# A change to a kernel

A Trainium2 kernel in raw Bass. Each change is traced through the code before it is run; then its result is given, and at the end why.

## The inputs

From the reference program:

~~~python
D_MODEL = 1024
BATCH = 1
SEQ = 256
DEPTH = 2
DEC_BATCH = 1
DEC_SEQ = 256
PAST_LEN = 128
N_EVEN = (DEPTH + 1) // 2
N_ODD = DEPTH // 2
EPS = 1e-6
SSD_HEADS = 16
SSD_HEAD_DIM = 64
SSD_INNER = SSD_HEADS * SSD_HEAD_DIM
SSD_GROUPS = 2
SSD_HPG = SSD_HEADS // SSD_GROUPS
SSD_STATE = 128
SSD_CONV = 3
SSD_CHUNK = 128
SSD_CONV_DIM = SSD_INNER + 2 * SSD_GROUPS * SSD_STATE
MLA_HEADS = 8
MLA_Q_LORA = 256
MLA_KV_LORA = 128
MLA_NOPE = 128
MLA_ROPE = 64
MLA_V = 128
MLA_QBLOCK = 128
ROPE_THETA = 10000.0
EVEN_IN = SSD_INNER + SSD_CONV_DIM + 2 * SSD_HEADS + MLA_Q_LORA + MLA_KV_LORA + MLA_ROPE
EVEN_MIX = SSD_INNER + MLA_HEADS * MLA_V
GLA_HEADS = 4
GLA_KEY = D_MODEL // 2
GLA_VAL = D_MODEL
GLA_HK = GLA_KEY // GLA_HEADS
GLA_HV = GLA_VAL // GLA_HEADS
GLA_GATE_RANK = 16
GLA_GATE_NORM = 16.0
GLA_CHUNK = 64
ODD_IN = 2 * GLA_KEY + 2 * GLA_VAL + 2 * GLA_GATE_RANK
D_FF = 2816
FFN_CONV = 3
kernel_name = 'hybrid_ssd_mla_gla_encoder'
~~~

The reference program's inputs, by name, type and shape:

~~~text
x_prompt: float32 [1, 256, 1024]
x_sample: float32 [1, 256, 1024]
hyb_w_in: float32 [1, 1024, 3040]
ssd_conv_w: float32 [1, 3, 1536]
ssd_conv_b: float32 [1, 1536]
ssd_a_log: float32 [1, 2, 16]
ssd_dt_bias: float32 [1, 2, 16]
ssd_d: float32 [1, 16]
ssd_norm_w: float32 [1, 1024]
mla_q_norm_w: float32 [1, 256]
mla_w_qb: float32 [1, 256, 1536]
mla_kv_norm_w: float32 [1, 128]
mla_w_kvb: float32 [1, 128, 2048]
hyb_w_out: float32 [1, 2048, 1024]
gla_w_in: float32 [1, 1024, 3104]
gla_w_gk2: float32 [1, 2, 16, 512]
gla_b_gk: float32 [1, 2, 512]
gla_norm_w: float32 [1, 256]
gla_w_out: float32 [1, 1024, 1024]
ffn_w_in: float32 [2, 1024, 5632]
ffn_conv_w: float32 [2, 3, 5632]
ffn_conv_b: float32 [2, 5632]
ffn_w_out: float32 [2, 2816, 1024]
norm_w: float32 [2, 4, 1024]
~~~

## The kernel

This version passes the check below. Parts that the changes do not touch are left out, as marked.

~~~python
from contextlib import ExitStack
import concourse.bass as bass
import numpy as np
from concourse import mybir
F32, F32R = mybir.dt.float32, mybir.dt.float32r
ACT, ALU, AX = mybir.ActivationFunctionType, mybir.AluOpType, mybir.AxisListType
P = 128
D = 1024
KD = D // P
SEQ, NREQ = 256, 2
T = SEQ * NREQ
NBLK = T // P
# ... lines 13 to 15 left out
QLORA, NOPE, ROPE, MHEADS = 256, 128, 64, 8
QSCALE = float(NOPE + ROPE) ** -0.5
GLA_HEADS, CH = 4, 64
# ... lines 19 to 21 left out
FF = 2816 // P
FOUT_PARTS = (8, 7, 7)
STREAM = [("hin", 24, (KD,)), ("mla", 8, (6, 4)), ("hout", 16, (KD,)), ("fin0", 2 * FF, (KD,)), ("fout0", 24, FOUT_PARTS),
          ("gin", 25, (KD,)), ("gout", 8, (KD,)), ("fin1", 2 * FF, (KD,)), ("fout1", 24, FOUT_PARTS)]
BASE, BLOCKS, _at = {}, [], 0
for _n, _c, _k in STREAM:
    BASE[_n] = _at
    _at += _c
# ... lines 30 to 35 stand in the diff
    had, seen = {s: s - 2 * SLOTS for s in range(SLOTS)}, [0] * MORE_SLOTS
    slot, after, loads, split_at = [], [], [], {}
    for f in range(TOTAL):
        first = [lo for lo, _ in WIDE if f in (lo, lo + 1)]
        if first:
            s, last = SLOTS + f - first[0], first[0] - 4
        else:
            wide = any(lo <= f < hi for lo, hi in WIDE)
# ... lines 44 to 55 left out
GROUP = {0: 4, 1: 3, 2: 4}
OUT = {0: ("hout", 2), 1: ("fout0", 3), 2: ("gout", 1), 3: ("fout1", 3)}
# ... lines 58 to 63 stand in the diff
               ("kvn", 1), ("bgk", 8), ("glan", 2), ("fw0", 132), ("fw1", 132), ("fb0", 44), ("fb1", 44), ("eps", 1)]:
    PCOLS[_n] = _at
    _at += _c
NPARAM = _at
# ... lines 68 to 70 left out
def build_program(nc, x_in, w_stream, w_gk, params, consts, rope, glac, out):
    ctx = ExitStack()
    with ctx:
        sems = {}
        def sem(name):
            if name not in sems:
                sems[name] = ctx.enter_context(nc.semaphore(name))
            return sems[name]
        def sb(name, cols, dtype=F32, stack=ctx, parts=P):
            return stack.enter_context(nc.sbuf_tensor(name, [parts, cols], dtype))
        xres = sb("xres", KD * T)
        raw, wlo, whi = [], [], []
# ... lines 83 to 100 left out
        par = sb("par", NPARAM)
        ident = sb("ident", P)
        ones = sb("ones", SEQ)
        small = sb("small", 16)
        with ExitStack() as s:
            xw_hi = sb("xw_hi", KD * T, F32R, s)
            xw_lo = sb("xw_lo", KD * T, F32R, s)
# ... lines 108 to 117 left out
        with ExitStack() as s:
# ... lines 119 to 122 left out
            cosin = sb("cosin", 2 * T, F32, s)
# ... lines 124 to 169 left out
        with ExitStack() as s:
# ... lines 171 to 175 left out
            with ExitStack() as q:
                with ExitStack() as q2:
                    wgk = sb("wgk", 2 * 4 * P, F32, q2)
# ... lines 179 to 196 left out
                gmask = sb("gmask", T + CH, F32, q)
                tri = sb("tri", 2 * P, F32, q)
# ... lines 199 to 204 left out
        bank = [ctx.enter_context(nc.psum_tensor(f"bank{i}", [P, T], F32)) for i in range(8)]
        def ck(t, c, n=1):
            return t[:, bass.ds(c * T, n * T)]
        def ckr(t, c, r, n=1):
            return t[:].rearrange("p (c r s) -> p c r s", r=NREQ, s=SEQ)[:, c:c + n, r]
        def of_request(t, r, n=SEQ):
            return t[:, r * n:(r + 1) * n]
        def prm(name, c=0):
            return par[:, bass.ds(PCOLS[name] + c, 1)]
# ... lines 214 to 232 left out
        raw_in = [sem(f"raw_in{i}") for i in range(MORE_SLOTS)]
        w_hi, w_lo, mm = sem("w_hi"), sem("w_lo"), sem("mm_block")
# ... lines 235 to 237 left out
        def load(sp, f):
            name, u, k0, kts = BLOCKS[f]
            if f in (WIDE[0][0], WIDE[0][0] + 1):
                sp.wait_ge(sem("mla_o"), MHEADS)
            elif f in (WIDE[1][0], WIDE[1][0] + 1):
                sp.wait_ge(sem("gla_s"), 2 * GLA_HEADS)
            elif f >= SLOTS:
                sp.wait_ge(mm, AFTER[f] + 1)
            sp.dma_start(raw[SLOT[f]][:, 0:kts * P], w_stream[name][u][:, k0 * P:(k0 + kts) * P]).then_inc(
                raw_in[SLOT[f]], 16)
        def hi(act, f):
            s, n = SLOT[f], BLOCKS[f][3] * P
            act.wait_ge(raw_in[s], LOADS[f] * 16)
# ... lines 251 to 257 stand in the diff
            for f in SPLIT_AT.get(at, ()):
                hi(act, f)
        def los(pool, at):
            for f in SPLIT_AT.get(at, ()):
                lo(pool, nc.gpsimd, f)
        def three(f, out_ap, ah, al, w, start, stop):
            s = SLOT[f]
            wh, wl = whi[s][:, w * P:(w + 1) * P], wlo[s][:, w * P:(w + 1) * P]
            first = nc.tensor.matmul(out_ap, wh, ah, start=start, stop=False)
            nc.tensor.matmul(out_ap, wh, al, start=False, stop=False)
            return first, nc.tensor.matmul(out_ap, wl, ah, start=False, stop=stop)
        def product(pe, f, out_ap, a_hi, a_lo, kts=None, k0=0, w0=0, start=True, stop=True, by_chunk=None, r=None,
# ... lines 270 to 276 stand in the diff
                if r is None:
                    ah, al = ck(a_hi, k0 + k), ck(a_lo, k0 + k)
                else:
                    ah, al = ckr(a_hi, k0 + k, r)[:, 0], ckr(a_lo, k0 + k, r)[:, 0]
                first, last = three(f, out_ap, ah, al, w0 + k, start and k == 0, stop and k == kts - 1)
                if frees_last and k == 0:
                    first.then_inc(mm, 1)
                if beside and done + k + 1 in beside:
                    beside[done + k + 1]()
            if last_of_block:
                last.then_inc(mm, 1)
            return last
        def m_norm(k):
            return (k // 2) * 32 + (k % 2) * 16 + 8
        def x_norm(k):
            return ((k + 1) // 2) * 32 + ((k + 1) % 2) * 16
# ... lines 293 to 304 left out
        def pe_out(pe, k, a_of_block, first_by_chunk=None, first_beside=None, banks_free=None):
            name, per = OUT[k]
            base = BASE[name]
            for c in range(GROUPED.get(k, 0), EARLY[k]):
# ... lines 309 to 314 left out
                for b in range(per):
                    src_hi, src_lo, k0, ready = a_of_block(b)
# ... lines 317 to 322 left out
            for r in range(NREQ):
                done = 0
                for c in LATE[k]:
# ... lines 326 to 329 left out
                    for b in range(per):
                        f = base + c * per + b
                        src_hi, src_lo, k0, ready = a_of_block(b)
                        last = product(pe, f, late_bank(k, c, r), src_hi, src_lo, k0=k0, r=r,
                                       start=b == 0, stop=b == per - 1, wait=r == 0, last_of_block=r == 1, done=done,
# ... lines 335 to 361 left out
        def pe_group(pe, k, name, banks):
            base = BASE[name]
            for r in range(NREQ):
                for c in range(KD):
# ... lines 366 to 372 stand in the diff
                            last.then_inc(mm, 1)
                    if r == 0 and c == 0:
# ... lines 375 to 377 left out
        def pe_res_sums(pe, k):
            pe.wait_ge(sem("res_red"), of("res_red", k) + NREQ)
            for b in range(NBLK):
                last = nc.tensor.matmul(bank[7][:, 4 + b:5 + b], sqacc[:, b * P:(b + 1) * P], ones[:, 0:1],
# ... lines 382 to 387 left out
        def act_out(act, k, m_tile, between=None):
            name, per = OUT[k]
            base = BASE[name]
            for c in range(EARLY[k]):
# ... lines 392 to 394 left out
                act.wait_ge(mm, base + (c + 1) * per)
# ... lines 396 to 399 left out
                nc.scalar.activation(ck(m_tile, c), obank(k, c)[:], ACT.Copy,
                                     scale=prm("norm", m_norm(k) + c)).then_inc(sem("out_m"), 1)
            his(act, base + EARLY[k] * per)
            nc.scalar.activation(small[:, k + 1:k + 2], prm("eps"), ACT.Sqrt)
            def late(r):
                for i, c in enumerate(LATE[k]):
                    if r == 0:
                        act.wait_ge(sem("out_late"), of("out_late", k) + i + 1)
                    else:
                        act.wait_ge(mm, base + (c + 1) * per)
                    nc.scalar.activation(of_request(cbuf[2 + i], r), late_bank(k, c, r),
                                         ACT.Square).then_inc(sem("out_lsq"), 1)
                    nc.scalar.activation(ckr(m_tile, c, r)[:, 0], late_bank(k, c, r), ACT.Copy,
                                         scale=prm("norm", m_norm(k) + c)).then_inc(sem("out_m"), 1)
# ... lines 414 to 435 left out
        def act_res_high(act, k, r, c0, c1):
            for c in range(c0, c1):
                act.wait_ge(sem("res_x"), of("res_x", k) + r * PAIRS + c // 2 + 1)
                nc.scalar.activation(ckr(xw_hi, c, r)[:, 0], ckr(xres, c, r)[:, 0], ACT.Copy,
                                     scale=prm("norm", x_norm(k) + c)).then_inc(sem("res_hi"), 1)
# ... lines 441 to 444 left out
        def act_res_rstd(act, k, at):
            act.wait_ge(sem("res_ss"), of("res_ss", k) + 1)
            nc.scalar.activation(small[:, 12:16], bank[7][:, 4:8], ACT.Sqrt, bias=prm("eps"),
                                 scale=1.0 / D).then_inc(sem("res_sd"), 1)
# ... lines 449 to 480 left out
        def dve_res(dve, k, m_tile):
# ... lines 482 to 485 left out
            def scale(r, i):
# ... lines 487 to 493 left out
            def last(i):
# ... lines 495 to 499 left out
                dve.wait_ge(sem("res_t"), of("res_t", k) + PAIRS + i + 1)
                x = ckr(xres, 2 * i, 1, 2)
                nc.vector.tensor_tensor(x, x, at, ALU.add).then_inc(sem("res_x"), 1)
            def add(r, i):
                dve.wait_ge(sem("res_t"), of("res_t", k) + r * PAIRS + i + 1)
                x = ckr(xres, 2 * i, r, 2)
                nc.vector.tensor_tensor(x, x, ckr(m_tile, 2 * i, r, 2), ALU.add).then_inc(sem("res_x"), 1)
            reciprocals(0)
            for r in range(NREQ):
# ... lines 509 to 513 left out
                for i in range(PAIRS):
# ... lines 515 to 517 left out
                    if i < PAIRS - 1 and k < 3:
                        scale(r, i + 1)
# ... lines 520 to 524 left out
        def dve_res_low(dve, k, r, c):
            dve.wait_ge(sem("res_hi"), of("res_hi", k) + r * KD + c + 1)
            nc.vector.scalar_tensor_tensor(out=ckr(xw_lo, c, r)[:, 0], in0=ckr(xres, c, r)[:, 0],
# ... lines 528 to 534 stand in the diff
            nc.vector.tensor_tensor(wgk_r[low, :], wgk[low, :], wgk_r[low, :].bitcast(F32), ALU.subtract).then_inc(
                sem("gate_w"), 1)
        def dve_res_rstd(dve, k, sqx):
            for r in range(NREQ):
                dve.wait_ge(sem("res_sq"), of("res_sq", k) + (r + 1) * PAIRS)
                nc.vector.tensor_reduce(of_request(sqacc, r),
                                        sqx[:].rearrange("p (c r s) -> p r s c", c=KD, r=NREQ)[:, r], AX.X,
                                        ALU.add).then_inc(sem("res_red"), 1)
            dve.wait_ge(sem("res_sd"), of("res_sd", k) + 1)
            nc.vector.reciprocal(small[:, 12:16], small[:, 12:16]).then_inc(sem("res_rs"), 1)
# ... lines 545 to 579 stand in the diff
                                           scalar=prm(w, of), in1=req(dst[:])[:, :, 1:SEQ], op0=ALU.mult,
                                           op1=ALU.add).then_inc(sem(taps), 1)
            dve.wait_ge(sem(taps), 2 * count + 1)
            nc.vector.scalar_tensor_tensor(out=req(dst[:])[:, :, 0:SEQ - 1], in0=req(src[:])[:, :, 1:SEQ],
                                           scalar=prm(w, of + 2 * n), in1=req(dst[:])[:, :, 0:SEQ - 1], op0=ALU.mult,
# ... lines 585 to 598 left out
        def act_fin(act, l):
            base = BASE[f"fin{l}"]
            for t in range(FF):
                for u in range(2):
# ... lines 603 to 605 left out
                    nc.scalar.activation(cbuf[u][:], ubuf[u][:], ACT.Identity, bias=prm(f"fb{l}", u * FF + t),
                                         scale=prm(f"fw{l}", 2 * FF + u * FF + t)).then_inc(sem("fin_mid"), 1)
# ... lines 608 to 616 left out
                nc.scalar.activation(ck(g_hi, t), cbuf[3][:], ACT.Copy).then_inc(sem("fin_hi"), 1)
        def dve_fin(dve, l):
            base = BASE[f"fin{l}"]
            def low(t):
                dve.wait_ge(sem("fin_hi"), of("fin_hi", l) + t + 1)
                nc.vector.tensor_tensor(ck(g_lo, t), cbuf[3][:], ck(g_hi, t).bitcast(F32), ALU.subtract).then_inc(
                    sem("fin_lo"), 1)
            for t in range(FF):
                for u in range(2):
                    j = 2 * t + u
                    dve.wait_ge(mm, base + j + 1)
# ... lines 628 to 652 left out
        def pe_hin(pe):
            base = BASE["hin"]
            pe_start(pe, [hbank(j) for j in range(3)])
            def block(j):
                if j == 22:
                    pe.wait_ge(sem("cb_set"), NBLK)
                elif j == 23:
                    pe.wait_ge(sem("hin_u"), 22)
                elif 5 <= j <= 20:
                    pe.wait_ge(sem("hin_u"), j - 2)
                product(pe, base + j, hbank(j)[:], xw_hi, xw_lo,
                        beside={1: lambda: pe_res_sums(pe, -1), 6: lambda: pe_res_spread(pe, -1)} if j == 3 else None)
# ... lines 665 to 671 stand in the diff
            for j in range(2 * SIDE, 24):
                block(j)
# ... lines 674 to 681 left out
        def act_hin(act):
            base = BASE["hin"]
            def conv(t, ft):
                for u in range(2):
# ... lines 686 to 689 left out
                    nc.scalar.activation(cbuf[u][:], ubuf[u][:], ACT.Identity, bias=prm("cb", c),
                                         scale=prm("cw", 12 + c)).then_inc(sem("hin_mid"), 1)
# ... lines 692 to 728 left out
            for j in range(2 * Z0, 24):
                gate(j)
                i = j - TURN0
                if 0 <= i < NBLK:
                    act.wait_ge(sem("xs_T"), 2 * i + 1)
                    nc.scalar.activation(xtok[0][:, i * T:(i + 1) * T], bank[4][:],
                                         ACT.Copy).then_inc(sem("xtok_act"), 1)
# ... lines 736 to 738 left out
        def dve_hin(dve):
            base = BASE["hin"]
            for j in range(4):
                dve.wait_ge(mm, base + j + 1)
# ... lines 743 to 745 left out
            def first(u):
                dve.wait_ge(mm, base + 2 * CONV0 + u + 1)
                scaled(dve, ubuf[u][:], hbank(2 * CONV0 + u)).then_inc(sem("hin_u"), 1)
            dve_dt(dve, first)
            def conv(t, ft):
                for u in range(2):
                    c = 2 * t + u - 4
                    if c >= 2:
                        dve.wait_ge(mm, base + 2 * t + u + 1)
# ... lines 755 to 757 left out
                    c = 2 * t + u - 4
                    dve_taps(dve, ubuf[u], cbuf[u], "cw", 12, c, "hin_mid", "hin_taps", c)
# ... lines 760 to 766 stand in the diff
                dve.wait_ge(mm, base + j + 1)
                if j < 2 * Z0 + 2:
# ... lines 769 to 794 left out
        def act_dt(act):
            act.wait_ge(sem("hin_u"), 1)
            nc.scalar.activation(cbuf[2][0:64, :], mq[0:64, 0:T], ACT.Abs,
                                 bias=prm("dtb")[0:64]).then_inc(sem("dt_act"), 1)
            act.wait_ge(sem("dt_act"), 1)
            nc.scalar.activation(cbuf[2][0:64, :], cbuf[2][0:64, :], ACT.Exp, scale=-1.0).then_inc(sem("dt_act"), 1)
            nc.scalar.activation(small[0:64, 0:1], prm("alog")[0:64], ACT.Exp).then_inc(sem("dt_act"), 1)
            act.wait_ge(sem("dt_act"), 3)
            nc.scalar.activation(cbuf[3][0:64, :], cbuf[2][0:64, :], ACT.Ln,
                                 bias=ones[0:64, 0:1]).then_inc(sem("dt_act"), 1)
# ... lines 805 to 812 left out
        def sp_reach(sp, c):
# ... lines 814 to 819 left out
            for u in range(2):
                for d in range(2):
                    row, at = 32 * d + 2 * c + u, P * (1 - d)
                    to = req(reach[c % 2][u * HDIM:(u + 1) * HDIM, :])[:, :, at:at + P]
                    sp.dma_start(to, req(gt_rows[row:row + 1, :])[:, :, at:at + P].broadcast_to([HDIM, NREQ, P])).then_inc(
# ... lines 825 to 831 left out
        def dve_dt_first(dve):
            dve.wait_ge(sem("hin_u"), 1)
            nc.vector.tensor_scalar(dt_f, mq[0:64, 0:T], prm("dtb")[0:64], DT_LEAST, ALU.add, ALU.max).then_inc(
                sem("dt_dve"), 1)
        def dve_dt(dve, meanwhile):
# ... lines 837 to 864 left out
            step(nc.vector.tensor_tensor(at_lo[:], a_f, at_both[0:64, :].bitcast(F32), ALU.subtract))
            dve.wait_ge(sem("dt_act"), 5)
            step(nc.vector.tensor_tensor(u_f, cbuf[2][0:64, :], a_f, ALU.subtract))
        def dve_dt_by_token(dve):
            dve.wait_ge(sem("dt_T"), 1)
# ... lines 870 to 876 stand in the diff
            nc.scalar.activation(never_r[:], con("never", 2 * P), ACT.Copy).then_inc(sem("picks"), 1)
        def pe_dt_turn(pe):
# ... lines 879 to 1034 left out
        def act_group_deviation(act):
            for g in range(2):
                act.wait_ge(sem("ssd_ss"), g + 1)
                nc.scalar.activation(group_rstd[g][:], bank[6 + g][:], ACT.Sqrt, bias=prm("eps"),
                                     scale=2.0 / D).then_inc(sem("ssd_sd"), 1)
# ... lines 1040 to 1054 left out
        def pe_spread(pe, n, first=False):
# ... lines 1056 to 1067 left out
        def pe_ssd(pe):
# ... lines 1069 to 1107 left out
            nc.tensor.matmul(bank[6][:], ones[:, 0:P], group_rstd[0][:], start=True, stop=True).then_inc(
# ... lines 1109 to 1113 left out
        def act_mla_deviation(act):
            act.wait_ge(sem("dt_dve"), 12)
            for i, n in enumerate((P, QLORA)):
                act.wait_ge(sem("mla_ss"), i + 1)
                nc.scalar.activation(cbuf[2 + i][:], bank[6 + i][:], ACT.Sqrt, bias=prm("eps"),
                                     scale=1.0 / n).then_inc(sem("mla_sd"), 1)
        def pe_mla_squares(pe):
            pe.wait_ge(sem("mla_sq"), 3)
            sq = [ebuf[i][:] for i in range(3)]
            nc.tensor.matmul(bank[6][:], ones[:, 0:P], sq[0], start=True, stop=True).then_inc(sem("mla_ss"), 1)
            nc.tensor.matmul(bank[7][:], ones[:, 0:P], sq[1], start=True, stop=False)
            nc.tensor.matmul(bank[7][:], ones[:, 0:P], sq[2], start=False, stop=True).then_inc(sem("mla_ss"), 1)
# ... lines 1126 to 1133 left out
        def act_mla_prep(act):
            act.wait_ge(sem("mla_n"), 3)
            act.wait_ge(sem("ssd_y"), 8)
            for i in range(2):
                nc.scalar.activation(ck(qn_hi, i), ck(mq, 2 + i), ACT.Copy, scale=prm("qn", i)).then_inc(
                    sem("mla_hi"), 1)
            act.wait_ge(sem("ssd_y"), 12)
            nc.scalar.activation(ckv_hi[:], ck(mq, 1), ACT.Copy, scale=prm("kvn")).then_inc(sem("mla_hi"), 1)
        def dve_mla_low(dve):
            for i, (dst, src, w) in enumerate(((ck(qn_lo, 0), ck(qn_hi, 0), prm("qn", 0)),
                                               (ck(qn_lo, 1), ck(qn_hi, 1), prm("qn", 1)),
                                               (ckv_lo[:], ckv_hi[:], prm("kvn")))):
                dve.wait_ge(sem("mla_hi"), i + 1)
                nc.vector.scalar_tensor_tensor(out=dst, in0=ck(mq, 1 + (i + 1) % 3), scalar=w, in1=src.bitcast(F32),
                                               op0=ALU.mult, op1=ALU.subtract).then_inc(sem("mla_lo"), 1)
        def pe_mla_prep(pe):
            pe.wait_ge(sem("ssd_both"), HEADS - 1)
# ... lines 1151 to 1157 stand in the diff
                                        ALU.mult).then_inc(sem("mla_kd"), 1)
        def dve_mla_prep(dve):
# ... lines 1160 to 1162 left out
        MLA_FIRST = ("rope", "q0", "k0", "v0", "v1", "q1", "k1")
        MLA_PARTS = ("q0", "k0", "v0", "v1", "rope", "q1", "k1")
# ... lines 1165 to 1172 left out
        def pe_mla(pe):
            base = BASE["mla"]
            def made(i, e):
                return 6 * i + e
            def queries(i, u):
# ... lines 1178 to 1184 stand in the diff
                        wait=False).then_inc(sem("mla_g"), 1)
            def keys(i, u):
                if u:
                    if i:
                        pe.wait_ge(sem("mla_pT_act"), 2 * i - 1)
# ... lines 1190 to 1196 stand in the diff
                        wait=False, frees_last=u == 1).then_inc(sem("mla_g"), 1)
            def by_token(i):
                s = SLOT[base + 2 * i + 1]
                for e in range(2):
# ... lines 1201 to 1204 left out
                    for h in range(2):
# ... lines 1206 to 1208 left out
                        nc.tensor.matmul(o, ckv_hi[:, tok], whi[s][:, 2 * P:4 * P], start=True, stop=False)
                        nc.tensor.matmul(o, ckv_lo[:, tok], whi[s][:, 2 * P:4 * P], start=False, stop=False)
                        last = nc.tensor.matmul(o, ckv_hi[:, tok], wlo[s][:, 2 * P:4 * P], start=False, stop=True)
                    last.then_inc(sem("mla_g"), 1)
            def rope(i):
# ... lines 1214 to 1220 stand in the diff
                        wait=False).then_inc(sem("mla_g"), 1)
            def even_part(i):
                queries(i, 0)
                keys(i, 0)
            def odd_part(i):
                rope(i)
                queries(i, 1)
                keys(i, 1)
            def scores(n):
# ... lines 1230 to 1234 left out
                for r in range(NREQ):
                    keys_of = slice(r * SEQ, (r + 1) * SEQ)
                    for qb in range(2):
                        o = bank[2 + r][:, qb * SEQ:(qb + 1) * SEQ]
                        q = slice(r * SEQ + qb * P, r * SEQ + (qb + 1) * P)
                        first = nc.tensor.matmul(o, qh[u][:, q], kh[u][:, keys_of], start=True, stop=False)
                        if n == 0 and r == 0 and qb == 0:
                            first.then_inc(mm, 1)
# ... lines 1243 to 1367 left out
        def dve_mla(dve):
            def rope(i, u):
# ... lines 1370 to 1385 left out
            def norm(n):
# ... lines 1387 to 1435 left out
        def pe_gin(pe):
# ... lines 1437 to 1457 left out
            for t in range(G0, 12):
# ... lines 1459 to 1468 left out
                                                   ck(gqkv, 8 + half * 4 + c)[:, blk * P:(blk + 1) * P], ident[:])
                    last.then_inc(sem("v_T"), 1)
# ... lines 1471 to 1479 stand in the diff
                if t:
# ... lines 1481 to 1484 left out
                nc.scalar.activation(cbuf[0][:], bank[4][:], ACT.Abs, bias=prm("bgk", t)).then_inc(sem("gate_act"), 1)
                act.wait_ge(sem("gate_act"), 3 * t + 1)
                nc.scalar.activation(cbuf[0][:], cbuf[0][:], ACT.Exp, scale=-1.0).then_inc(sem("gate_act"), 1)
# ... lines 1488 to 1490 left out
                nc.scalar.activation(cbuf[1][:], cbuf[0][:], ACT.Ln, bias=ones[:, 0:1]).then_inc(sem("gate_act"), 1)
# ... lines 1492 to 1494 left out
            nc.scalar.activation(carry[:], carry[:], ACT.Exp, scale=GK_NORM).then_inc(sem("carry_exp"), 1)
            for n in range(4):
                act_gate_exps(act, n)
            for t in range(G0, 12):
                for u in range(2):
# ... lines 1500 to 1503 left out
                    if u == 0:
                        act.wait_ge(sem("v_T"), 2 * (t - G0) + 1)
                        nc.scalar.activation(vtok[:, (t - G0) * D:(t - G0) * D + T], bank[2][:], ACT.Copy).then_inc(
# ... lines 1507 to 1536 left out
        def dve_gin(dve):
            base = BASE["gin"]
            def part(d):
                def body(t, ft):
                    for u in range(2):
                        dve.wait_ge(mm, base + 2 * t + u + 2)
# ... lines 1543 to 1551 left out
                    nc.vector.tensor_tensor(ubuf[0][:], ubuf[0][:], cbuf[1][:], ALU.subtract).then_inc(
                        sem("gate_sub"), 1)
                    dve.wait_ge(sem("gate_sub"), t + 1)
                    nc.vector.tensor_tensor_scan(out=way(d, gl[:, bass.ds(t * T, T)]),
                                                 data0=way(d, gmask[:, d:d + T]), data1=way(d, ubuf[0][:]),
# ... lines 1557 to 1559 left out
            dve.wait_ge(mm, base + 1)
            scaled(dve, lr[:], gbank(0)).then_inc(sem("gin_u"), 1)
            dve.wait_ge(sem("gin_u"), 1)
            nc.vector.tensor_copy(lr_r[:], lr[:]).then_inc(sem("gate_lr"), 1)
            dve.wait_ge(sem("gate_lr"), 1)
# ... lines 1565 to 1572 stand in the diff
            part(1)(G0 - 1, G0 - 1)
            dve.wait_ge(sem("gate_scan"), G0)
            dve_carries(dve)
            for t in range(G0, 12):
                for u in range(2):
                    dve.wait_ge(mm, base + 2 * t + u + 2)
# ... lines 1579 to 1608 left out
        def act_gate_exps(act, n):
# ... lines 1610 to 1616 left out
            nc.scalar.activation(qt[n % 4][:], gl[:, f], ACT.Exp, scale=GK_NORM).then_inc(sem("gla_e"), 1)
            nc.scalar.activation(ek[n % 4][:], gl[:, f], ACT.Exp, scale=-GK_NORM).then_inc(sem("gla_e"), 1)
# ... lines 1619 to 1623 left out
        def dve_keys(dve, n):
# ... lines 1625 to 1633 left out
            if d == 0:
                own = kks(n)[:, :, 0:3 * step].rearrange("p r (c y) -> p r c y", y=step)[:, :, :, 0:CH]
                first, other = 0, 3
            else:
                own = kks(n)[:, :, CH:].rearrange("p r (c y) -> p r c y", y=step)[:, :, :, SEQ:]
                first, other = 1, 0
# ... lines 1640 to 1673 left out
        def pe_gla(pe):
# ... lines 1675 to 1724 left out
            def outs(hd):
# ... lines 1726 to 1732 stand in the diff
                        first, last = three(base + c, bank[c][:], ck(xw_hi, k), ck(xw_lo, k), k, k == 0, k == KD - 1)
                    if hd == GLA_HEADS - 1:
                        last.then_inc(mm, 1)
# ... lines 1736 to 1758 left out
        def act_gla(act):
            def cross_scores(hd, d):
# ... lines 1761 to 1763 left out
                for r in range(NREQ):
                    at = (2 * r + d) * SEQ + (1 - d) * P
                    nc.scalar.activation(att[hd % 2][:, at:at + P],
                                         sbank(d, r)[:, d * SEQ + (1 - d) * P:d * SEQ + (2 - d) * P],
                                         ACT.Copy, scale=QG).then_inc(sem("gla_att_b" if d else "gla_att_f"), 1)
            def outs(hd):
                for w in range(2):
                    act.wait_ge(sem("gla_o"), 2 * hd + w + 1)
                    nc.scalar.activation(ck(gqkv, 8 + 2 * hd + w), bank[5 + w][:], ACT.Copy).then_inc(
# ... lines 1773 to 1777 left out
            def deviation(hd):
                act.wait_ge(sem("gla_ss"), hd + 1)
                at = slice(hd * NBLK, (hd + 1) * NBLK)
                nc.scalar.activation(gsum[:, at], bank[7][:, at], ACT.Sqrt, bias=prm("eps"),
                                     scale=1.0 / (2 * P)).then_inc(sem("gla_sd"), 1)
            def high(hd):
                for c in (2 * hd, 2 * hd + 1):
                    act.wait_ge(sem("gla_fin"), 2 * c + 2)
                    nc.scalar.activation(ck(xw_hi, c), ck(gg, c), ACT.Copy).then_inc(sem("gla_hi"), 1)
# ... lines 1787 to 1815 left out
        def dve_gla(dve):
# ... lines 1817 to 1849 left out
            def low(hd):
                if hd == 1:
                    dve.wait_ge(sem("gla_lo"), 2)
                dve.wait_ge(sem("gla_o"), 2 * hd + 2)
                for c in (2 * hd, 2 * hd + 1):
                    dve.wait_ge(sem("gla_hi"), c + 1)
                    nc.vector.tensor_tensor(ck(xw_lo, c), ck(gg, c), ck(xw_hi, c).bitcast(F32),
                                            ALU.subtract).then_inc(sem("gla_lo"), 1)
# ... lines 1858 to 1882 left out
        def pool_gla(pool):
# ... lines 1884 to 1895 left out
            for c in range(2):
                pool.wait_ge(sem("gla_hi"), c + 1)
                nc.gpsimd.tensor_tensor(ck(xw_lo, c), ck(gg, c), ck(xw_hi, c).bitcast(F32),
                                        ALU.subtract).then_inc(sem("gla_lo"), 1)
            lo(pool, nc.gpsimd, BASE["gout"] + 3)
            squares(3)
            for f in (4, 5):
                lo(pool, nc.gpsimd, BASE["gout"] + f)
# ... lines 1904 to 1916 stand in the diff
                if f == BASE["hin"] + 16:
                    sp_reach(sp, 0)
                    sp_reach(sp, 1)
                if f == REACH_AT:
                    for c in range(2, KD):
                        sp_reach(sp, c)
                load(sp, f)
            for r in range(NREQ):
                for i in range(PAIRS):
                    if r == NREQ - 1 and i == PAIRS - 1:
# ... lines 1927 to 1940 stand in the diff
            act_out(act, 0, m_hyb)
            act_res(act, 0, m_hyb)
# ... lines 1943 to 1948 left out
            act_res(act, 2, m_gla)
            act_fin(act, 1)
# ... lines 1951 to 1958 stand in the diff
            pool_hin(pool)
            pool_ssd(pool)
# ... lines 1961 to 1968 left out
            pool_out(pool, 3)
            m, x = (ckr(t, KD - 2, 1, 2) for t in (m_ffn, xres))
# ... lines 1971 to 1983 stand in the diff
            dve_hin(dve)
# ... lines 1985 to 1998 left out
        def _(pe):
# ... lines 2000 to 2019 left out
def _layout(i):
# ... lines 2021 to 2029 left out
    sample["hin"] = _tiles(i["hyb_w_in"][0], cols)
    qb, kvb = i["mla_w_qb"][0], i["mla_w_kvb"][0]
    queries, keys = [], []
    for h in range(0, MHEADS, 2):
        q_at, kv_at = h * (NOPE + ROPE), h * 2 * P
        nope = [q_at + a(P), q_at + NOPE + ROPE + a(P)]
        rope = np.concatenate([q_at + NOPE + a(ROPE), q_at + 2 * NOPE + ROPE + a(ROPE)])
# ... lines 2037 to 2050 left out
    wgk = np.zeros((P, 2, 4 * P), f32)
# ... lines 2052 to 2055 left out
    par = np.zeros((P, NPARAM), f32)
# ... lines 2057 to 2077 left out
def _constants():
# ... lines 2079 to 2094 left out
    gmask = np.tile((np.arange(T + CH) % CH != 0).astype(f32), (P, 1))
    return cst, np.concatenate(table, 1), np.concatenate([gmask, f32(QG) * up, f32(QG) * up.T], 1)
def kernel(**inputs):
# ... lines 2098 to 2101 left out
    cst, rope, glac = _constants()
# ... lines 2103 to 2113 left out
~~~

## The check

Each version is built for the chip and then run in the instruction-level simulator with its race detector on. The run must end, and the outputs must be finite and agree with the reference within bounds. A version can fail by a data race, a semaphore race, a deadlock, NaN or inf, wrong values, a read of memory that it has not written, or a refusal by the build. The simulator fills memory that was never written with NaN and refuses most reads of bytes that still belong to an earlier tile. The race detector takes semaphore waits and drains, with what follows from them, as order. Queue order serves between TensorE's matmuls and transposes, except in the row-tile case below; on another engine it does not order a compute instruction's write after an earlier compute instruction's read, whatever the distance. It also counts as data races, when nothing orders them, two engines on one PSUM bank and 32-partition quadrant, reads included; two matmuls from different row tiles of one tiling mode into one bank and quadrant; and two Pool instructions in which different Q7 cores both read or both write the same 16 partitions, the cores being counted from each operand's start partition. A wait on an engine's compute instruction covers its earlier compute instructions. Most reads of SBUF or PSUM bytes last written under another tensor's name are refused, padding included.

## Change 1, to the kernel above

~~~diff
--- before.py
+++ after.py
@@ -30,6 +30,8 @@
     BLOCKS += [(_n, _u // len(_k), sum(_k[:_u % len(_k)]), _k[_u % len(_k)]) for _u in range(_c)]
 TOTAL = _at
 SLOTS, MORE_SLOTS = 4, 6
+PIECES, FIRST = ((0, 2), (2, 4), (4, 8)), 2
+HALVES = ((0, 4), (4, 8))
 SLOT_AT = FF * T * 2 + 640
 WIDE = [(BASE["hout"] + 4, BASE["gin"] + 9), (BASE["gout"] + 3, TOTAL)]
 def _slots():
@@ -58,6 +60,7 @@
 PAIRS = KD // 2
 TURN = {0: 2, 1: 3, 2: 2, 3: 4}
 GROUPED = {2: 4}
+WARM = 4
 PCOLS = {}
 _at = 0
 for _n, _c in [("norm", 64), ("cw", 36), ("cb", 12), ("dtb", 1), ("alog", 1), ("dskip", 8), ("ssdn", 8), ("qn", 2),
@@ -251,7 +254,7 @@
             nc.scalar.activation(whi[s][:, 0:n], raw[s][:, 0:n], ACT.Copy).then_inc(w_hi, 1)
         def lo(eng, engine, f):
             s, n = SLOT[f], BLOCKS[f][3] * P
-            eng.wait_ge(w_hi, f + 1)
+            eng.wait_ge(w_hi, f + 1 - FIRST)
             engine.tensor_tensor(wlo[s][:, 0:n], raw[s][:, 0:n], whi[s][:, 0:n].bitcast(F32),
                                  ALU.subtract).then_inc(w_lo, 1)
         def his(act, at):
@@ -270,7 +273,7 @@
                     last_of_block=True, wait=True, frees_last=False, beside=None, done=0):
             kts = BLOCKS[f][3] if kts is None else kts
             if wait:
-                pe.wait_ge(w_lo, f + 1)
+                pe.wait_ge(w_lo, f + 1 - FIRST)
             for k in range(kts):
                 if by_chunk is not None:
                     pe.wait_ge(sem(by_chunk[0]), by_chunk[1] + k0 + k + 1)
@@ -366,7 +369,7 @@
                     pe.wait_ge(sem("res_lo"), of("res_lo", k) + r * KD + c + 1)
                     for j in range(GROUP[k]):
                         if r == 0 and c == 0:
-                            pe.wait_ge(w_lo, base + j + 1)
+                            pe.wait_ge(w_lo, base + j + 1 - FIRST)
                         first, last = three(base + j, of_request(banks[j], r), ckr(xw_hi, c, r)[:, 0],
                                             ckr(xw_lo, c, r)[:, 0], c, c == 0, c == KD - 1)
                         if r == 1 and c == KD - 1:
@@ -528,7 +531,7 @@
                                            scalar=prm("norm", x_norm(k) + c), in1=ckr(xw_hi, c, r)[:, 0].bitcast(F32),
                                            op0=ALU.mult, op1=ALU.subtract).then_inc(sem("res_lo"), 1)
         def dve_gate_weights(dve):
-            dve.wait_ge(sem("wgk_in"), 16)
+            dve.wait_ge(sem("gla_in"), 48)
             nc.vector.tensor_copy(wgk_r[:], wgk[:]).then_inc(sem("gate_w"), 1)
             dve.wait_ge(sem("gate_w"), 1)
             low = slice(64, 96)
@@ -545,35 +548,80 @@
             if k == 1:
                 dve_gate_weights(dve)
             dve.wait_ge(sem("res_rstd"), of("res_rstd", k) + 1)
+        def piece(t, q, of=PIECES):
+            return t[:, of[q][0] * P:of[q][1] * P]
+        def load_piece(eng, q):
+            eng.dma_start(piece(raw[0], q), piece(w_stream["hin"][0], q)).then_inc(
+                sem(f"w0_in{q}") if q else raw_in[0], 16)
+        def load_x(sp, i):
+            r, c = i // PAIRS, 2 * (i % PAIRS)
+            at = (r * KD + c) * SEQ
+            sp.dma_start(ckr(xres, c, r, 2), x_in[:, at:at + 2 * SEQ].rearrange("p (c s) -> p c s", s=SEQ)).then_inc(
+                sem(f"x_in{i}"), 16)
         def act_start(act):
-            hi(act, 0)
+            def high(r, c):
+                if c % 2 == 0:
+                    act.wait_ge(sem(f"x_in{r * PAIRS + c // 2}"), 16)
+                nc.scalar.activation(ckr(xw_hi, c, r)[:, 0], ckr(xres, c, r)[:, 0], ACT.Copy,
+                                     scale=prm("norm", x_norm(-1) + c)).then_inc(sem("res_hi"), 1)
+            def first_high(q):
+                act.wait_ge(sem(f"w0_in{q}") if q else raw_in[0], 16)
+                nc.scalar.activation(piece(whi[0], q), piece(raw[0], q), ACT.Copy).then_inc(sem("w0_hi"), 1)
+            first_high(0)
+            act.wait_ge(sem("norm_in"), 16)
+            high(0, 0)
+            high(0, 1)
+            first_high(1)
+            for c in range(2, KD):
+                high(0, c)
+            for c in range(KD):
+                high(1, c)
             act.wait_ge(sem("par_in"), 16)
-            for r in range(NREQ):
-                for c in range(KD):
-                    if c % 2 == 0:
-                        act.wait_ge(sem(f"x_in{r * PAIRS + c // 2}"), 16)
-                    nc.scalar.activation(ckr(xw_hi, c, r)[:, 0], ckr(xres, c, r)[:, 0], ACT.Copy,
-                                         scale=prm("norm", x_norm(-1) + c)).then_inc(sem("res_hi"), 1)
-            hi(act, 1)
             hi(act, 2)
             for r in range(NREQ):
                 act_res_squares(act, -1, r, zbuf)
         def pool_start(pool):
-            pool.wait_ge(w_lo, 2)
+            def low(f, q, of=PIECES):
+                nc.gpsimd.tensor_tensor(piece(wlo[f], q, of), piece(raw[f], q, of), piece(whi[f], q, of).bitcast(F32),
+                                        ALU.subtract).then_inc(sem("first_lo"), 1)
+            pool.wait_ge(sem("w0_hi"), 2)
+            low(0, 1)
+            pool.wait_ge(sem("w0_in2"), 16)
+            nc.gpsimd.tensor_copy(piece(whi[0], 2), piece(raw[0], 2)).then_inc(sem("first_hi"), 1)
+            pool.wait_ge(sem("first_hi"), 1)
+            low(0, 2)
+            pool.wait_ge(raw_in[1], 16)
+            nc.gpsimd.tensor_copy(whi[1][:], raw[1][:]).then_inc(sem("first_hi"), 1)
+            pool.wait_ge(sem("first_hi"), 2)
+            for h in range(2):
+                low(1, h, HALVES)
             lo(pool, nc.gpsimd, 2)
         def dve_start(dve):
-            lo(dve, nc.vector, 0)
+            dve.wait_ge(sem("w0_hi"), 1)
+            nc.vector.tensor_tensor(piece(wlo[0], 0), piece(raw[0], 0), piece(whi[0], 0).bitcast(F32),
+                                    ALU.subtract).then_inc(sem("dve_first"), 1)
             for r in range(NREQ):
                 for c in range(KD):
                     dve_res_low(dve, -1, r, c)
-            lo(dve, nc.vector, 1)
         def pe_start(pe, banks):
             pe.wait_ge(sem("ones_set"), 1)
+            for _ in range(WARM):
+                nc.tensor.matmul(bank[7][:, 0:SEQ], ones[:, 0:P], ones[:], start=True, stop=True)
             for r in range(NREQ):
-                product(pe, 0, of_request(banks[0], r), xw_hi, xw_lo, r=r, wait=r == 0, last_of_block=r == 1,
-                        by_chunk=("res_lo", r * KD))
-            for j in (1, 2):
-                product(pe, j, banks[j][:], xw_hi, xw_lo)
+                for c in range(KD):
+                    if r == 0 and c == 0:
+                        pe.wait_ge(sem("dve_first"), 2)
+                    elif r == 0 and c in (2, 4):
+                        pe.wait_ge(sem("first_lo"), c // 2)
+                    pe.wait_ge(sem("res_lo"), r * KD + c + 1)
+                    first, last = three(0, of_request(banks[0], r), ckr(xw_hi, c, r)[:, 0], ckr(xw_lo, c, r)[:, 0], c,
+                                        c == 0, c == KD - 1)
+            last.then_inc(mm, 1)
+            for h in range(2):
+                pe.wait_ge(sem("first_lo"), h + 3)
+                product(pe, 1, banks[1][:], xw_hi, xw_lo, kts=KD // 2, k0=h * KD // 2, w0=h * KD // 2, start=h == 0,
+                        stop=h == 1, last_of_block=h == 1, wait=False)
+            product(pe, 2, banks[2][:], xw_hi, xw_lo)
         def dve_taps(dve, src, dst, w, n, of, center, taps, count):
             dve.wait_ge(sem(center), count + 1)
             nc.vector.scalar_tensor_tensor(out=req(dst[:])[:, :, 1:SEQ], in0=req(src[:])[:, :, 0:SEQ - 1],
@@ -665,7 +713,7 @@
             for j in range(3, 2 * SIDE):
                 if j == 4:
                     pe.wait_ge(sem("ident_in"), 16)
-                    pe.wait_ge(sem("cst_in"), 16)
+                    pe.wait_ge(sem("cst_in"), 32)
                 block(j)
             pe_dt_turn(pe)
             pe_mla_squares(pe)
@@ -760,7 +808,7 @@
             turns(dve, CONV0, SIDE, conv)
             dve_dt_by_token(dve)
             turns(dve, SIDE, Z0, conv)
-            dve.wait_ge(sem("cst_in"), 16)
+            dve.wait_ge(sem("cst_in"), 32)
             dve.wait_ge(sem("ident_in"), 16)
             for j in range(2 * Z0, 24):
                 u = j % 2
@@ -870,7 +918,7 @@
             nc.vector.tensor_copy(cols[:], bank[2][:]).then_inc(sem("dt_dve"), 1)
         def act_picks(act):
             act.wait_ge(sem("ident_in"), 16)
-            act.wait_ge(sem("cst_in"), 16)
+            act.wait_ge(sem("cst_in"), 32)
             for h in (slice(0, 64), slice(64, 128)):
                 nc.scalar.activation(ident_r[h, :], ident[h, h], ACT.Copy).then_inc(sem("picks"), 1)
             nc.scalar.activation(eye_r[:], ident[:], ACT.Copy).then_inc(sem("picks"), 1)
@@ -1151,7 +1199,6 @@
             nc.tensor.matmul(bank[2][:], con("seldup"), ck(mq, 0), start=True, stop=True)
             nc.tensor.matmul(bank[3][:], con("selrot"), ck(mq, 0), start=True, stop=True).then_inc(sem("mla_kr"), 1)
         def dve_mla_rotated(dve):
-            dve.wait_ge(sem("rope_in"), 16)
             dve.wait_ge(sem("mla_kr"), 1)
             for i in range(2):
                 nc.vector.tensor_tensor(kr_part[i][:], bank[2 + i][:], cosin[:, i * T:(i + 1) * T],
@@ -1178,7 +1225,7 @@
                 if u:
                     pe.wait_ge(sem("mla_act"), made(i, 4 if i else 2))
                 elif i:
-                    pe.wait_ge(w_lo, base + 2 * i + 1)
+                    pe.wait_ge(w_lo, base + 2 * i + 1 - FIRST)
                     pe.wait_ge(sem("mla_act"), made(i, 0))
                     pe.wait_ge(sem("mla_qr"), 4 * i)
                 product(pe, base + 2 * i, bank[u][:], qn_hi, qn_lo, kts=2, w0=2 * u, last_of_block=False,
@@ -1190,7 +1237,7 @@
                     else:
                         pe.wait_ge(sem("mla_act"), made(0, 3))
                 else:
-                    pe.wait_ge(w_lo, base + 2 * i + 2)
+                    pe.wait_ge(w_lo, base + 2 * i + 2 - FIRST)
                     if i:
                         pe.wait_ge(sem("mla_act"), made(i, -1))
                 product(pe, base + 2 * i + 1, k_bank(i, u)[:], ckv_hi, ckv_lo, kts=1, w0=u, last_of_block=False,
@@ -1214,7 +1261,7 @@
                 if i:
                     pe.wait_ge(sem("mla_act"), made(i, 3))
                 else:
-                    pe.wait_ge(w_lo, base + 1)
+                    pe.wait_ge(w_lo, base + 1 - FIRST)
                     pe.wait_ge(sem("mla_lo"), 3)
                     pe.wait_ge(sem("ssd_y"), 13)
                 product(pe, base + 2 * i, rope_bank(i)[:], qn_hi, qn_lo, kts=2, w0=4, last_of_block=False,
@@ -1471,9 +1518,9 @@
                 block(2 + 2 * t)
         def act_gla_loads(act):
             act.wait_ge(sem("out_m"), of("out_m", 2))
-            act.dma_start(wgk[:], w_gk).then_inc(sem("wgk_in"), 16)
-            act.dma_start(gmask[:], glac[:, 0:T + CH]).then_inc(sem("gmask_in"), 16)
-            act.dma_start(tri[:], glac[:, T + CH:T + CH + 2 * P]).then_inc(sem("tri_in"), 16)
+            act.dma_start(wgk[:], w_gk).then_inc(sem("gla_in"), 16)
+            act.dma_start(gmask[:], glac[:, 0:T + CH]).then_inc(sem("gla_in"), 16)
+            act.dma_start(tri[:], glac[:, T + CH:T + CH + 2 * P]).then_inc(sem("gla_in"), 16)
         def act_gin(act):
             base = BASE["gin"]
             def body(t, ft):
@@ -1565,8 +1612,6 @@
             low = slice(32, 64)
             nc.vector.tensor_tensor(lr_r[low, :], lr[low, :], lr_r[low, :].bitcast(F32), ALU.subtract).then_inc(
                 sem("gate_lr"), 1)
-            dve.wait_ge(sem("gmask_in"), 16)
-            dve.wait_ge(sem("tri_in"), 16)
             part(0)(0, 0)
             turns(dve, 1, 4, part(0))
             turns(dve, 4, G0 - 1, part(1))
@@ -1726,7 +1771,7 @@
                 base = BASE["gout"]
                 for c in range(GROUPED[2]):
                     if hd == 0:
-                        pe.wait_ge(w_lo, base + c + 1)
+                        pe.wait_ge(w_lo, base + c + 1 - FIRST)
                     for k in (2 * hd, 2 * hd + 1):
                         if c == 0:
                             pe.wait_ge(sem("gla_lo"), k + 1)
@@ -1904,13 +1949,16 @@
         block = ctx.enter_context(nc.Block())
         @block.sync
         def _(sp):
-            load(sp, 0)
-            for r in range(NREQ):
-                for i in range(PAIRS):
-                    at = (r * KD + 2 * i) * SEQ
-                    sp.dma_start(ckr(xres, 2 * i, r, 2), x_in[:, at:at + 2 * SEQ].rearrange(
-                        "p (c s) -> p c s", s=SEQ)).then_inc(sem(f"x_in{r * PAIRS + i}"), 16)
+            load_x(sp, 0)
+            load_x(sp, 1)
+            load_piece(sp, 2)
+            load_x(sp, 2)
+            load_x(sp, 3)
             load(sp, 1)
+            load_x(sp, 4)
+            sp.dma_start(par[:, 64:], params[:, 64:]).then_inc(sem("par_in"), 16)
+            for i in range(5, 8):
+                load_x(sp, i)
             load(sp, 2)
             sp.dma_start(ident[:], consts[:, 0:P]).then_inc(sem("ident_in"), 16)
             for f in range(3, TOTAL):
@@ -1927,14 +1975,15 @@
                         break
                     sp.wait_ge(sem("res_x"), of("res_x", 3) + r * PAIRS + i + 1)
                     sp.dma_start(ckr(out, 2 * i, r, 2), ckr(xres, 2 * i, r, 2)).then_inc(sem("out_stored"), 16)
-            sp.wait_ge(sem("out_stored"), (NREQ * PAIRS - 1) * 16)
-            sp.wait_ge(sem("last_stored"), 16)
+            sp.wait_ge(sem("out_stored"), NREQ * PAIRS * 16)
         @block.scalar
         def _(act):
-            act.dma_start(par[:], params).then_inc(sem("par_in"), 16)
+            load_piece(act, 0)
+            act.dma_start(par[:, 0:64], params[:, 0:64]).then_inc(sem("norm_in"), 16)
+            load_piece(act, 1)
             act_start(act)
             act.dma_start(cst[:], consts[:, P:NCONST]).then_inc(sem("cst_in"), 16)
-            act.dma_start(cosin[:], rope).then_inc(sem("rope_in"), 16)
+            act.dma_start(cosin[:], rope).then_inc(sem("cst_in"), 16)
             act_hin(act)
             act_ssd(act)
             act_mla(act)
@@ -1951,8 +2000,8 @@
             act_out(act, 3, m_ffn)
             act.wait_ge(sem("last_sp"), 1)
             nc.scalar.activation(rstd[:, 0:SEQ], bank[5][:, 0:SEQ], ACT.Copy).then_inc(sem("last_rstd"), 1)
-            act.wait_ge(sem("last_x"), 1)
-            act.dma_start(ckr(out, KD - 2, 1, 2), ckr(xres, KD - 2, 1, 2)).then_inc(sem("last_stored"), 16)
+            act.wait_ge(sem("last_x"), 2)
+            act.dma_start(ckr(out, KD - 2, 1, 2), ckr(xres, KD - 2, 1, 2)).then_inc(sem("out_stored"), 16)
         @block.gpsimd
         def _(pool):
             pool_start(pool)
@@ -1971,13 +2020,13 @@
             pool.wait_ge(sem("out_m"), of("out_m", 4))
             pool.wait_ge(sem("last_rstd"), 1)
             nc.gpsimd.tensor_tensor(m, m, rstd[:, 0:SEQ].unsqueeze(1).broadcast_to([P, 2, SEQ]), ALU.mult).then_inc(
-                sem("last_t"), 1)
-            pool.wait_ge(sem("last_t"), 1)
+                sem("last_x"), 1)
+            pool.wait_ge(sem("last_x"), 1)
             nc.gpsimd.tensor_tensor(x, x, m, ALU.add).then_inc(sem("last_x"), 1)
         @block.vector
         def _(dve):
-            nc.vector.memset(ones[:], 1.0).then_inc(sem("ones_set"), 1)
-            dve.wait_ge(sem("ones_set"), 1)
+            nc.vector.memset(ones[:], 1.0).then_inc(sem("dve_first"), 1)
+            dve.wait_ge(sem("dve_first"), 1)
             dve_start(dve)
             dve.wait_ge(sem("ident_in"), 16)
             dve_res_rstd(dve, -1, zbuf)
~~~

### Trace

1. The hunks, in order.
 - Constants: PIECES, FIRST=2, HALVES and WARM=4 are new.
 - `lo`, `product`, `pe_group`, the MLA waits and the gout wait: each `w_hi` or `w_lo` threshold drops by FIRST.
 - `dve_gate_weights`: waits `gla_in` 48. The three act loads of wgk, gmask and tri now share `gla_in`, and the waits on `gmask_in` and `tri_in` go.
 - Start functions: block 0 is loaded and split in three pieces and block 1 in halves, with new semaphores `w0_in1`, `w0_in2`, `w0_hi`, `first_hi`, `first_lo` and `dve_first`. PE gains four warm matmuls into bank 7.
 - `cst_in` waits become 32, with cosin's load folded in and `rope_in` gone.
 - SP: new load order, par[:, 64:] on `par_in`, final wait on `out_stored` 128. ACT: pieces 0 and 1, and par[:, 0:64] on `norm_in`. Tail: `last_t` and `last_stored` fold into `last_x` and `out_stored`.
 - DVE block: the ones memset increments `dve_first` instead of `ones_set`, and the wait after it follows.

2. Is the shift by FIRST consistent? `hi(act, 2)` is now the first `w_hi` increment. In `lo` for f=2 the wait is 2+1-2=1, which matches. `product` on block 2 waits `w_lo` 1, which Pool's `lo(pool, nc.gpsimd, 2)` gives. For f=3 both are 2. For the MLA wait, block base+2i has f+1-FIRST. The printed waits agree with one another. Some users of `w_lo` may stand in lines left out; those are not judged.

3. Do the pieces cover block 0? Columns are 0:256, 256:512 and 512:1024, so all eight k tiles are loaded. ACT issues pieces 0 and 1, and SP issues piece 2. ACT waits `raw_in[0]` 16 and `w0_in1` 16, and makes whi pieces 0 and 1 with `w0_hi` 1 and 2. Pool waits `w0_hi` 2 before `low(0, 1)`, then `w0_in2` 16 before its copy of piece 2, then `first_hi` 1 before reading that copy. Block 1: `raw_in[1]` 16, copy, `first_hi` 2, then two halves. So `first_lo` goes 1 (piece 1), 2 (piece 2), 3 and 4 (the halves). PE waits `first_lo` 1 at c=2, 2 at c=4, then h+3 = 3 and 4. Each wait covers its bytes. `raw_in[0]` still receives one 16 for block 0, so `LOADS[f] * 16` keeps its count.

4. Is the parameter tile covered? `norm` is the first entry with 64 columns, so par[:, 0:64] is exactly it. ACT waits `norm_in` before `high(0, 0)`. DVE's `dve_res_low` reads norm columns after `res_hi`, which follows that wait. The rest of par arrives on `par_in`, which ACT waits before `hi(act, 2)` and the squares. DVE readers of the other columns whose waits are left out cannot be followed fully.

5. Do the merged DMA semaphores hold? Two DMAs share `cst_in`, and every printed wait is 32, the full sum, so no partial count can be mistaken for one of them. `gla_in` is 3*16=48, waited once at 48. In `dve_mla_rotated` the removed `rope_in` wait is replaced by the earlier `cst_in` 32 on DVE in `dve_hin`. The gmask and tri reads come after `dve_gate_weights` on DVE, called in `dve_res_rstd` for k=1, before `dve_gin`. `out_stored`: SP issues 7 stores, ACT one, 8*16=128, equal to NREQ*PAIRS*16. All are full-count waits.

6. The tail: Pool's multiply makes `last_x` 1, Pool waits 1, and the add makes it 2. ACT waits 2 before the store. Both increments are Pool's and the second follows a wait on the first, so the order is fixed.

7. What does PE wait for first? `pe_start` opens with the unchanged line `pe.wait_ge(sem("ones_set"), 1)`. The warm matmuls read ones, so that wait is meant to cover the memset. Who increments `ones_set`? Before the change it was `nc.vector.memset(ones[:], 1.0).then_inc(sem("ones_set"), 1)`. After it the line reads `nc.vector.memset(ones[:], 1.0).then_inc(sem("dve_first"), 1)`. The next line, `dve.wait_ge(sem("dve_first"), 1)`, is satisfied by it. No printed line any longer increments `ones_set`. `sem(name)` makes a semaphore on first request, so naming it still builds, and it is a distinct one that stays at 0.

8. Could some other line supply it? The ones tile has one printed memset, and the start of DVE's block is fully printed around it. Lines left out might in principle hold an increment, yet the only purpose of the name was this memset, and none is shown. `dve_first` itself is consistent: 1 by the memset, 2 by `wlo` piece 0, which PE would wait for with `pe.wait_ge(sem("dve_first"), 2)`, but PE never gets there.

9. Following the stop by hand. PE sits at its first instruction and no matmul runs, so `mm` stays 0. `pe_hin` begins with `pe_start`, hence no block of hin ends. DVE finishes its `res_low` work, then passes `ident_in` and in `dve_res_rstd` reaches `dve.wait_ge(sem("res_sd"), ...)`, which needs ACT's Sqrt after `res_ss`, which belongs to PE's sums. ACT gets through `act_start` and later needs PE results. Pool ends `pool_start` and goes on to wait for later work. SP's `load` for f >= SLOTS waits `mm` at AFTER[f]+1 and stops too. Nothing that moves is upstream of `ones_set`, so no schedule frees PE.

10. Remaining places. The warm matmuls put 256 fp32 columns in bank 7, within one bank, each with start=True. The later sums in bank 7 are TensorE's too, so queue order serves. Block 1's product is split in two calls with start only at h=0 and stop at h=1, and `last_of_block` at h=1 gives one `mm`. Pool's new operands are all SBUF tiles, which GpSimd may access.

11. Weighing. The piecewise start, the shifted counts and the merged DMA semaphores close on printed lines. The wait on `ones_set` has no remaining increment, is met at PE's first instruction, and holds on every schedule. No possible race comes ahead of it with certainty. The forecast is a hang: PE waits for ever and the other engines stall behind it.

Verdict before the run: it deadlocks (chance of passing: 3 in 100).

### Result

The version deadlocked.

~~~text
DeadlockException: Deadlock detected!
simulate(): machine quiescent with 46 timeline(s) still parked — deadlock:
  core 0 I-2493: parked on SemWait { wait: SyncWait { sync_type: semaphore, id: 106, ant_name: Some("w_hi"), wait_mode: sem_ge_imm, wait_value: Some(3), wait_reg: None }, receive_overhead_ns: 35 }
[cut]
~~~

## Trying a fix

Step 7 of the trace found this fault. The shown line, `w_hi` parked at 3, is its downstream effect: by `f + 1 - FIRST` it fits `lo` of block 4, whose load waits on `mm`. The message is cut before any line for `ones_set`.

~~~diff
--- before.py
+++ after.py
@@ -605,5 +605,5 @@
                     dve_res_low(dve, -1, r, c)
         def pe_start(pe, banks):
-            pe.wait_ge(sem("ones_set"), 1)
+            pe.wait_ge(sem("dve_first"), 1)
             for _ in range(WARM):
                 nc.tensor.matmul(bank[7][:, 0:SEQ], ones[:, 0:P], ones[:], start=True, stop=True)
~~~

The memset raises `dve_first` to 1, so PE can run the warm matmuls over written `ones`. The second increment comes after DVE's own wait on the first, so the wait for 1 is ordered, and the wait for 2 still covers `wlo` piece 0. No semaphore is added. The remaining risk is a left-out wait on `ones_set`, an unshifted left-out count, or a later race that the stop concealed; the printed counts make these less likely. Chance of passing: 88 in 100.

The patched version passed the check.

The run confirms that with PE waiting on `dve_first` the version ends with correct outputs and no reported race; the patched version was not run on a chip. The patch cures the fault: the memset itself raises the awaited count. It adds no order beyond the one that PE's wait gave before the change, and gives up no part of the change. The printed lines show no other wait on `ones_set` to mend.

## Why change 1 failed

The rule comes from the code: a semaphore wait needs an increment that reaches its count, and `sem(name)` creates any name on request, so the build accepts one that stays at 0. Before the change the memset of `ones` raised `ones_set`, the name for which PE waited. A chip would hang as well (not run), since the Trainium skill's page "Debugging Trainium Hangs" gives unsatisfiable semaphore waits as a usual cause.

The trace in hindsight. The trace's forecast of a hang was right. Steps 7 and 9 decided it and hold in that: one looked for the producer of `ones_set`, the other followed the stall to `mm` and SP's `load`. They place the wait as PE's first instruction although the opening of the PE block is left out, and step 8 leans on no left-out line incrementing `ones_set`. The patched version, which changes this wait alone, passes and settles that doubt. For the checker it also settles the doubts of steps 2 and 4 about left-out `w_lo` waits and readers of `par`. The trace named no second fault.

To carry over. When a change renames the semaphore on a producer, list every wait on the old name and find an increment that still feeds it, especially where a helper creates any requested semaphore name without complaint.
